# Reordering of the early key, query and value input pieces, a later Toeplitz table DMA, and a finer per-direction schedule for the RG-LRU steps

A Trainium2 kernel in raw Bass, reviewed for correctness before it was run.

## The reference

~~~python
import jax, jax.numpy as jnp
from jax import lax
import numpy as np
D_MODEL = 2048
BATCH = 1
SEQ = 256
DEPTH = 1
CTX_LEN = 256
GRID_W = 64
N_BRANCH = 4
BRANCH_W = D_MODEL // N_BRANCH
GROUP_W = 128
N_GROUPS = BRANCH_W // GROUP_W
N_IN_SLICES = 8
IN_W = N_IN_SLICES * BRANCH_W
POOL_WINDOWS = (2, 4, 8, 16)
CHUNK = 128
CONV_W = 4
LRU_C = 8.0
NA_HEADS = N_GROUPS
NA_HEAD_DIM = GROUP_W
NA_WIN_R = 8
NA_WIN_C = 16
D_FF = -(-(8 * D_MODEL) // (3 * 256)) * 256
EPS = 1e-6
NEG_INF = -1e30
kernel_name = "hybrid_pool_sgu_rglru_natten_gated_merge"
def rms_norm(x, g):
    xf = x.astype(jnp.float32)
    y = xf * lax.rsqrt(jnp.mean(xf * xf, axis=-1, keepdims=True) + EPS)
    return (y * g.astype(jnp.float32)).astype(x.dtype)
def layer_norm(x, g):
    xf = x.astype(jnp.float32)
    xc = xf - jnp.mean(xf, axis=-1, keepdims=True)
    y = xc * lax.rsqrt(jnp.mean(xc * xc, axis=-1, keepdims=True) + EPS)
    return (y * g.astype(jnp.float32)).astype(x.dtype)
def adaln(cond, w_mod, b_mod):
    m = (jax.nn.silu(cond) @ w_mod + b_mod).reshape(cond.shape[:-1] + (6, D_MODEL))
    return tuple(jnp.expand_dims(m[..., i, :], -2) for i in range(6))
def modulate(xn, shift, scale):
    return xn * (1.0 + scale) + shift
def heads(z):
    return z.reshape(z.shape[0], z.shape[1], NA_HEADS, NA_HEAD_DIM)
def block_diag_linear(z, w, b):
    B, L, _ = z.shape
    y = jnp.einsum('blgc,gcd->blgd', z.reshape(B, L, N_GROUPS, GROUP_W), w)
    return y.reshape(B, L, BRANCH_W) + b
def pool_branch(z, w_pool, pool_scale):
    B, L, _ = z.shape
    zf = z.astype(jnp.float32)
    cs = jnp.concatenate([jnp.zeros((B, 1, BRANCH_W), jnp.float32), jnp.cumsum(zf, axis=1)], axis=1)
    t = jnp.arange(L)
    outs = []
    for gi, w in enumerate(POOL_WINDOWS):
        lo = jnp.clip(t - w // 2, 0, L)
        hi = jnp.clip(t + w // 2, 0, L)
        sl = slice(gi * GROUP_W, (gi + 1) * GROUP_W)
        csg = cs[..., sl]
        mean = (csg[:, hi] - csg[:, lo]) / (hi - lo).astype(jnp.float32)[None, :, None]
        outs.append(mean - zf[..., sl])
    pooled = jnp.concatenate(outs, axis=-1).astype(z.dtype)
    y = jnp.einsum('blgc,gcd->blgd', pooled.reshape(B, L, N_GROUPS, GROUP_W), w_pool)
    return y.reshape(B, L, BRANCH_W) * pool_scale
def spatial_gating(u, v, ln_g, w_sp, b_sp):
    B, L, _ = v.shape
    vn = layer_norm(v, ln_g).reshape(B, L // CHUNK, CHUNK, N_GROUPS, GROUP_W)
    mixed = jnp.einsum('gpq,bnqgc->bnpgc', w_sp, vn) + b_sp.T[None, None, :, :, None]
    return u * mixed.reshape(B, L, BRANCH_W)
def centred_depthwise_conv(z, w, b):
    L = z.shape[1]
    left = CONV_W // 2
    zp = jnp.pad(z, ((0, 0), (left, CONV_W - 1 - left), (0, 0)))
    out = zp[:, 0:L] * w[0] + b
    for k in range(1, CONV_W):
        out = out + zp[:, k:k + L] * w[k]
    return out
def _affine_combine(lhs, rhs):
    a_l, b_l = lhs
    a_r, b_r = rhs
    return a_l * a_r, a_r * b_l + b_r
def rg_lru(z, w_r, b_r, w_i, b_i, lam, h0, reverse):
    r = jax.nn.sigmoid(block_diag_linear(z, w_r, b_r).astype(jnp.float32))
    i = jax.nn.sigmoid(block_diag_linear(z, w_i, b_i).astype(jnp.float32))
    log_a = -LRU_C * r * jax.nn.softplus(-lam.astype(jnp.float32))
    a = jnp.exp(log_a)
    b = jnp.sqrt(-jnp.expm1(2.0 * log_a)) * (i * z.astype(jnp.float32))
    a_cum, b_cum = lax.associative_scan(_affine_combine, (a, b), axis=1, reverse=reverse)
    return a_cum * h0[:, None, :] + b_cum
def neighbourhood_attention(q, k, v, k_ctx, v_ctx, rpb):
    B, L, H, Dh = q.shape
    rows = L // GRID_W
    wr = min(NA_WIN_R, rows)
    r_idx = jnp.arange(rows)
    key_rows = jnp.clip(r_idx - wr // 2, 0, rows - wr)[:, None] + jnp.arange(wr)[None, :]
    col = jnp.arange(GRID_W)
    col_start = jnp.clip(col - NA_WIN_C // 2, 0, GRID_W - NA_WIN_C)
    col_ok = (col[None, :] >= col_start[:, None]) & (col[None, :] < col_start[:, None] + NA_WIN_C)
    qg = q.reshape(B, rows, GRID_W, H, Dh)
    kg = k.reshape(B, rows, GRID_W, H, Dh)[:, key_rows]
    vg = v.reshape(B, rows, GRID_W, H, Dh)[:, key_rows]
    scale = Dh ** -0.5
    s_loc = jnp.einsum('brqhd,brjkhd->brhqjk', qg, kg).astype(jnp.float32) * scale
    d_row = key_rows - r_idx[:, None] + (NA_WIN_R - 1)
    d_col = jnp.clip(col[None, :] - col[:, None] + (NA_WIN_C - 1), 0, 2 * NA_WIN_C - 2)
    bias = rpb[:, d_row[:, None, :, None], d_col[None, :, None, :]]
    s_loc = s_loc + jnp.moveaxis(bias, 0, 1)[None].astype(jnp.float32)
    s_loc = jnp.where(col_ok[:, None, :], s_loc, NEG_INF).reshape(B, rows, H, GRID_W, wr * GRID_W)
    s_ctx = jnp.einsum('brqhd,bkhd->brhqk', qg, k_ctx).astype(jnp.float32) * scale
    p = jax.nn.softmax(jnp.concatenate([s_loc, s_ctx], axis=-1), axis=-1).astype(q.dtype)
    p_loc = p[..., :wr * GRID_W].reshape(B, rows, H, GRID_W, wr, GRID_W)
    p_ctx = p[..., wr * GRID_W:]
    out = jnp.einsum('brhqjk,brjkhd->brqhd', p_loc, vg) + jnp.einsum('brhqk,bkhd->brqhd', p_ctx, v_ctx)
    return out.reshape(B, L, H * Dh)
def context_attention(q, k, v):
    B, C, H, Dh = q.shape
    s = jnp.einsum('bqhd,bkhd->bhqk', q, k).astype(jnp.float32) * (Dh ** -0.5)
    p = jax.nn.softmax(s, axis=-1).astype(q.dtype)
    return jnp.einsum('bhqk,bkhd->bqhd', p, v).reshape(B, C, H * Dh)
def merge_branches(h, ys, w_branch, w_gate, w_out):
    merged = jax.nn.sigmoid(h @ w_gate[:, 0]) * (ys[0] @ w_branch[0])
    for n in range(1, N_BRANCH):
        merged = merged + jax.nn.sigmoid(h @ w_gate[:, n]) * (ys[n] @ w_branch[n])
    return merged @ w_out
def swiglu(h, w_g, w_u, w_d):
    return (jax.nn.silu(h @ w_g) * (h @ w_u)) @ w_d
def setup_inputs(seed: int = 0) -> dict:
    key = jax.random.key(seed)
    ks = jax.random.split(key, 32)
    f32 = jnp.float32
    D = D_MODEL
    def nrm(k, shape, std):
        return jax.random.normal(k, shape, f32) * std
    a_c = jax.random.uniform(ks[21], (DEPTH, 2, BRANCH_W), f32, 0.9, 0.999)
    a_base = a_c ** (1.0 / LRU_C)
    return {
        "x": nrm(ks[0], (BATCH, SEQ, D), 1.0),
        "c": nrm(ks[1], (BATCH, D), 1.0),
        "ctx": nrm(ks[2], (BATCH, CTX_LEN, D), 1.0),
        "c_ctx": nrm(ks[3], (D,), 1.0),
        "w_mod": nrm(ks[4], (DEPTH, D, 6 * D), 0.5 * D ** -0.5),
        "b_mod": nrm(ks[5], (DEPTH, 6 * D), 0.02),
        "g_mix": 1.0 + nrm(ks[6], (DEPTH, D), 0.02),
        "g_ffn": 1.0 + nrm(ks[7], (DEPTH, D), 0.02),
        "g_final": 1.0 + nrm(ks[8], (D,), 0.02),
        "w_in": nrm(ks[9], (DEPTH, D, IN_W), D ** -0.5),
        "w_pool": nrm(ks[10], (DEPTH, N_GROUPS, GROUP_W, GROUP_W), GROUP_W ** -0.5),
        "pool_scale": 1.0 + nrm(ks[11], (DEPTH, BRANCH_W), 0.1),
        "gmlp_ln_g": 1.0 + nrm(ks[12], (DEPTH, BRANCH_W), 0.02),
        "w_sp": nrm(ks[13], (DEPTH, N_GROUPS, CHUNK, CHUNK), CHUNK ** -0.5),
        "b_sp": 1.0 + nrm(ks[14], (DEPTH, N_GROUPS, CHUNK), 0.1),
        "conv_w": nrm(ks[15], (DEPTH, CONV_W, BRANCH_W), CONV_W ** -0.5),
        "conv_b": nrm(ks[16], (DEPTH, BRANCH_W), 0.02),
        "w_rg": nrm(ks[17], (DEPTH, 2, N_GROUPS, GROUP_W, GROUP_W), GROUP_W ** -0.5),
        "b_rg": nrm(ks[18], (DEPTH, 2, BRANCH_W), 0.1),
        "w_ig": nrm(ks[19], (DEPTH, 2, N_GROUPS, GROUP_W, GROUP_W), GROUP_W ** -0.5),
        "b_ig": nrm(ks[20], (DEPTH, 2, BRANCH_W), 0.1),
        "lru_lam": jnp.log(a_base) - jnp.log1p(-a_base),
        "rpb": nrm(ks[22], (DEPTH, NA_HEADS, 2 * NA_WIN_R - 1, 2 * NA_WIN_C - 1), 0.1),
        "w_branch": nrm(ks[23], (DEPTH, N_BRANCH, BRANCH_W, D), BRANCH_W ** -0.5),
        "w_gate": nrm(ks[24], (DEPTH, D, N_BRANCH, D), D ** -0.5),
        "w_out": nrm(ks[25], (DEPTH, D, D), D ** -0.5),
        "w_ffn_gate": nrm(ks[26], (DEPTH, D, D_FF), D ** -0.5),
        "w_ffn_up": nrm(ks[27], (DEPTH, D, D_FF), D ** -0.5),
        "w_ffn_down": nrm(ks[28], (DEPTH, D_FF, D), D_FF ** -0.5),
    }
def reference(x, c, ctx, c_ctx, w_mod, b_mod, g_mix, g_ffn, g_final, w_in, w_pool, pool_scale,
              gmlp_ln_g, w_sp, b_sp, conv_w, conv_b, w_rg, b_rg, w_ig, b_ig, lru_lam, rpb,
              w_branch, w_gate, w_out, w_ffn_gate, w_ffn_up, w_ffn_down):
    B = x.shape[0]
    for l in range(DEPTH):
        last = l == DEPTH - 1
        sh1, sc1, gt1, sh2, sc2, gt2 = adaln(c, w_mod[l], b_mod[l])
        csh1, csc1, cgt1, csh2, csc2, cgt2 = adaln(c_ctx, w_mod[l], b_mod[l])
        hx = modulate(rms_norm(x, g_mix[l]), sh1, sc1)
        hc = modulate(rms_norm(ctx, g_mix[l]), csh1, csc1)
        x_pool, x_u, x_v, x_lru, x_lg, x_q, x_k, x_val = jnp.split(hx @ w_in[l], N_IN_SLICES, axis=-1)
        c_pool, c_u, c_v, c_lru, c_lg, c_q, c_k, c_val = jnp.split(hc @ w_in[l], N_IN_SLICES, axis=-1)
        k_ctx, v_ctx = heads(c_k), heads(c_val)
        c_conv = centred_depthwise_conv(c_lru, conv_w[l], conv_b[l])
        h_zero = jnp.zeros((B, BRANCH_W), jnp.float32)
        hc_f = rg_lru(c_conv, w_rg[l, 0], b_rg[l, 0], w_ig[l, 0], b_ig[l, 0], lru_lam[l, 0], h_zero, False)
        hc_b = rg_lru(c_conv, w_rg[l, 1], b_rg[l, 1], w_ig[l, 1], b_ig[l, 1], lru_lam[l, 1], h_zero, True)
        y_pool = pool_branch(x_pool, w_pool[l], pool_scale[l])
        y_sgu = spatial_gating(x_u, x_v, gmlp_ln_g[l], w_sp[l], b_sp[l])
        x_conv = centred_depthwise_conv(x_lru, conv_w[l], conv_b[l])
        hx_f = rg_lru(x_conv, w_rg[l, 0], b_rg[l, 0], w_ig[l, 0], b_ig[l, 0], lru_lam[l, 0], hc_f[:, -1], False)
        hx_b = rg_lru(x_conv, w_rg[l, 1], b_rg[l, 1], w_ig[l, 1], b_ig[l, 1], lru_lam[l, 1], hc_b[:, 0], True)
        y_lru = (hx_f + hx_b).astype(x.dtype) * jax.nn.gelu(x_lg)
        y_na = neighbourhood_attention(heads(x_q), heads(x_k), heads(x_val), k_ctx, v_ctx, rpb[l])
        x_mixed = x + gt1 * merge_branches(hx, [y_pool, y_sgu, y_lru, y_na], w_branch[l], w_gate[l], w_out[l])
        if not last:
            yc_pool = pool_branch(c_pool, w_pool[l], pool_scale[l])
            yc_sgu = spatial_gating(c_u, c_v, gmlp_ln_g[l], w_sp[l], b_sp[l])
            yc_lru = (hc_f + hc_b).astype(ctx.dtype) * jax.nn.gelu(c_lg)
            yc_na = context_attention(heads(c_q), k_ctx, v_ctx)
            ctx = ctx + cgt1 * merge_branches(hc, [yc_pool, yc_sgu, yc_lru, yc_na], w_branch[l], w_gate[l], w_out[l])
            hc2 = modulate(rms_norm(ctx, g_ffn[l]), csh2, csc2)
            ctx = ctx + cgt2 * swiglu(hc2, w_ffn_gate[l], w_ffn_up[l], w_ffn_down[l])
        hx2 = modulate(rms_norm(x_mixed, g_ffn[l]), sh2, sc2)
        x = x_mixed + gt2 * swiglu(hx2, w_ffn_gate[l], w_ffn_up[l], w_ffn_down[l])
    return rms_norm(x, g_final)
_drawn_inputs = setup_inputs
def setup_inputs(seed=0):
    import zlib
    import numpy as np
    out = dict(_drawn_inputs(seed))
    spreads = {}
    factors = {'g_mix': 5.79,
     'g_ffn': 33.597,
     'g_final': 23.021,
     'pool_scale': 14.576,
     'gmlp_ln_g': 67.16,
     'b_sp': 14.015,
     'b_rg': 23.971,
     'b_ig': 20.673,
     'rpb': 200.0,
     'conv_b': 10.387}
    for name, (base, spread) in spreads.items():
        noise = np.random.default_rng([zlib.crc32(name.encode()), seed]).standard_normal(out[name].shape)
        drawn = base * np.exp(spread * noise) if base else spread * noise
        out[name] = __import__('jax').numpy.asarray(drawn.astype(out[name].dtype))
    for name, factor in factors.items():
        out[name] = (out[name] * factor).astype(out[name].dtype)
    return out
~~~

## The kernel before

This version passed the check below.

Parts that the change does not touch are left out, as marked.

~~~python
from contextlib import ExitStack
import numpy as np
import concourse.bass as bass
from concourse import mybir
F32 = mybir.dt.float32
F32R = mybir.dt.float32r
ALU = mybir.AluOpType
ACT = mybir.ActivationFunctionType
AX_X = mybir.AxisListType.X
P = 128
D = 2048
T = 256
KT = D // P
BW = 512
G4 = BW // P
NB = 4
DFF = 5632
FC = DFF // BW
RING = 4
PC = 2 * BW
GRID = 64
WIN_R, WIN_C = 8, 16
POOL_WINDOWS = (2, 4, 8, 16)
VALUE_BANKS = (6, 7, 4, 5)
PAD = 8
ZW = T + 2 * PAD
CONV = 4
LW = T + CONV
EPS = 1e-6
MASKED = -1e30
NDR = 7
PITCH = 128
CHUNKS, CW = 8, 2 * P
KIND_SLICE = {"keys": 6, "queries": 5, "values": 7}
INPUTS = [("keys", 0), ("queries", 0), ("keys", 1), ("queries", 1), ("values", 0), ("values", 1)]
INPUTS += [(("keys", "queries")[p % 2], p // 2) for p in range(4, 16)]
KEYS_1, VALUES_1, STARTED = 2, 5, 18
CHUNK_INPUTS = ((0,), (1, 2), (3, 4, 5), (6, 7), (8, 9), (10, 11), (12, 13), (14, 15))
INPUT_AT = ({6: (0,)}, {2: (1,), 6: (2,)}, {1: (3,), 4: (4,), 7: (5,)}, {2: (6,), 6: (7,)}, {2: (8,), 6: (9,)},
            {2: (10,), 6: (11,)}, {2: (12,), 6: (13,)}, {2: (14,), 6: (15,)})
DEAL = (None, (3, 3, 5, 3), (0, 8, 0, 10), (0, 8, 0, 8), (0, 8, 0, 8), (0, 8, 0, 8), (0, 8, 0, 7), (0, 7, 0, 7))
MOD_RING = 9
WIN0 = 0
MIX0 = WIN0 + 8 * 8
BLK = NB * 8 + NB * 2
OUT0 = MIX0 + 4 * BLK
FFN0 = OUT0 + 4 * 8
LOOP0 = FFN0 + 16
PRE0 = LOOP0 + (FC - 2) * 24
LAST0 = PRE0 + 24
ENDING = [(FC - 2, 0), (FC - 2, 1), (FC - 1, 0), (FC - 1, 1), (FC - 2, 2), (FC - 1, 2), (FC - 2, 3), (FC - 1, 3)]
S_POOL, S_U, S_V, S_LRU, S_LG, S_Q, S_K, S_VAL = range(8)
WIN_ORDER = (S_K, S_Q, S_VAL, S_LRU, S_POOL, S_V, S_U, S_LG)
PA_BMOD, PA_GMIX, PA_GFFN = 0, 96, 112
PB_PS, PB_CW, PB_CB, PB_BR, PB_BI, PB_LAM = 0, 4, 20, 24, 32, 40
PB_N = 48
CST_MASK, CST_N = 128, 192
ATT_A, ATT_B = 26, 43
POOL_AT = (52, 54, 56, 58)
SMALL_MM = 61
MOD2_0, EARLY, MOD_TILES = 24, 2, 3 * KT
MOD_AT = [[t for t in range(MOD_TILES) if 4 + t * 32 // MOD_TILES == w] for w in range(BLK)]
MOD_TURN_AT, MOD_READ_AT, MG_TURN_AT = (2, 17, 28), (6, 21, 32), 8
BRANCH = (0, 1, 3, 2)
LRU_AT = (66, 73, 80, 87)
class Own:
    def __init__(self, eng, sem):
        self.eng, self.sem, self.n, self.i, self.per = eng, sem, 0, None, 0
    def did(self, ins):
        ins.then_inc(self.sem, 1)
        self.n += 1
        return ins
    def wait(self, back=0):
        n = self.n - back
        self.eng.wait_ge(self.sem, n if self.i is None else n + self.i * self.per)
    def enter(self, i, first, per):
        self.i, self.per, self.n0 = i, per, self.n
        self.n -= first * per
    def leave(self, first, count):
        assert self.n + first * self.per - self.n0 == self.per, (self.n + first * self.per - self.n0, self.per)
        self.i = None
        self.n = self.n0 + count * self.per
def build(nc, x, c, ctx, c_ctx, w_mod, b_mod, g_mix, g_ffn, g_final, w_in, w_pool, pool_scale,
# ... lines 84 to 86 left out
    with ctxs:
        def sb(name, shape, dt=F32):
            return ctxs.enter_context(nc.sbuf_tensor(name, shape, dt))
        def sem(name):
            return ctxs.enter_context(nc.semaphore(name))
        RAW = sb("RAW", [P, RING, PC])
        HI = sb("HI", [P, RING, PC], F32R)
        LO = sb("LO", [P, RING, PC], F32R)
        H = sb("H", [P, 2, KT, 2, T], F32R)
        HX = H[:, 1, :, :, :]
        Y = H[:, 0, :, :, :]
        HID = H[:, 0, 0:G4, :, :]
        HIDL = H[:, 0, G4:2 * G4, :, :]
        SCF = sb("SCF", [P, 2, KT])
        CST = sb("CST", [P, CST_N])
        IDENT = CST[:, 0:P]
        PA = sb("PA", [P, P])
        PB = sb("PB", [P, PB_N])
# ... lines 105 to 108 left out
        EPSC = sb("EPSC", [P, 1])
        ST = sb("ST", [P, 64])
        LRC = sb("LRC", [P, 8, 8])
        MR = sb("MR", [P, 2, BW])
        ACCM = sb("ACCM", [P, 2, BW])
        ATT = sb("ATT", [P, 8704])
        XT = ATT[:, 0:8192].rearrange("p (s k t) -> p s k t", s=2, k=KT)
        PAROW = ATT[:, 8192:8320]
        PBROW = ATT[0:PB_N, 8320:8448]
        RP = ATT[0:NB * NDR, 8448:8576]
        KTT = ATT[:, 0:2048].rearrange("p (h t) -> p h t", h=G4)
        VAL = ATT[:, 2048:4096].rearrange("p (s n) -> p s n", s=4)
        QT = ATT[:, 4096:5120].rearrange("p (h t) -> p h t", h=G4)
        TB = ATT[:, 5120:6656].rearrange("p (h j n) -> p h j n", h=G4, j=6)
        PT = ATT[:, 6656:8704].rearrange("p (h j t) -> p h j t", h=2, j=4)
        S4 = ATT[:, 0:4096].rearrange("p (n e) -> p n e", n=NB)
        MG = ATT[:, 4096:8192].rearrange("p (f e) -> p f e", f=4)
        LT = ATT[:, 4096:8192].rearrange("p (u a e) -> p u a e", u=2, a=4)
        ACC = ATT[:, 0:4096].rearrange("p (n e) -> p n e", n=4)
        SG = ATT[:, 4096:5120]
        TG = ATT[:, 5120:6144]
        HD = ATT[:, 6144:7168]
        BR = sb("BR", [P, 12896])
        XTOK = BR[:, 0:8192].rearrange("p (s n) -> p s n", s=4)
        MROW = BR[:, 8192:8448]
        SHP = BR[:, 8704:9216].rearrange("p (k n) -> p k n", k=KT)
        RAWX = BR[:, 9216:12288].rearrange("p (s e) -> p s e", s=3)
        CROW = BR[0:2 * KT, 8192:8320]
        SCP = BR[:, 12288:12800].rearrange("p (k n) -> p k n", k=KT)
        PICK = BR[:, 12800:12804]
        KEYS_SUM = BR[:, 4096:6144]
        VALUES_SUM = BR[:, 6144:8192]
        LP = BR[:, 0:2080].rearrange("p (g s w) -> p g s w", g=G4, s=2)
        LG = BR[:, 2080:3104]
        RC = BR[:, 2080:3104].rearrange("p (g t) -> p g t", g=G4)
        U = BR[:, 3104:4128].rearrange("p (g t) -> p g t", g=G4)
        V = BR[:, 4128:5152].rearrange("p (s n) -> p s n", s=2)
        ZP = BR[:, 5152:6240].rearrange("p (g w) -> p g w", g=G4)
        Z = BR[:, 6240:7264].rearrange("p (b e) -> p b e", b=2)
        YF = BR[:, 7264:8288].rearrange("p (g t) -> p g t", g=G4)
        PR = BR[:, 6240:8288].rearrange("p (u e) -> p u e", u=4)
        SW = BR[:, 8288:11360].rearrange("p (m n) -> p m n", m=24)
        WSPT = BR[:, 11360:11872].rearrange("p (g n) -> p g n", g=G4)
        LNG = BR[:, 11872:12384]
        BSP = BR[:, 12384:12896]
        HS = BR[:, 11360:11616]
        XM = BR[:, 0:4096].rearrange("p (s n) -> p s n", s=2)
        HF = BR[:, 4096:8192].rearrange("p (k t) -> p k t", k=KT)
        DIAG = BR[:, 4096:6144].rearrange("p (k n) -> p k n", k=KT)
        ACCG = BR[:, 4096:6144].rearrange("p (m n) -> p m n", m=4)
        MR4 = BR[:, 8192:10240].rearrange("p (s e) -> p s e", s=4)
        ACCB = BR[:, 10368:11904].rearrange("p (s e) -> p s e", s=3)
        JUNK = ATT[:, 8192:8704]
        TMP = ATT[:, 7168:8192].rearrange("p (s n) -> p s n", s=2)
        DG = ATT[:, 7168:7424].rearrange("p (s n) -> p s n", s=2)
        GROW = (MR[:, 0, :], MR[:, 1, :], ACCM[:, 0, :], ACCM[:, 1, :])
        GROWS = (MR.rearrange("p s e -> p (s e)"), ACCM.rearrange("p s e -> p (s e)"))
        GFB = BR[:, 10368:12416]
        ONES = BR[:, 10240:10240 + P]
        OTOK = ATT[:, 0:4096].rearrange("p (n s e) -> p n s e", n=4, s=2)
        ps = ctxs.enter_context(nc.psum_tensor("ps", [P, 8, BW], F32))
# ... lines 170 to 182 left out
        toeplitz = nc.dram_tensor("toeplitz_rows", [NB * NDR * GRID * PITCH], F32, kind="Internal").ap()
# ... lines 184 to 189 left out
        S = {}
# ... lines 191 to 203 left out
        def _(sp):
# ... lines 205 to 212 left out
            def input_piece(p):
# ... lines 214 to 217 left out
                sp.dma_start(RAW[:, p % RING, :].rearrange("p (t n) -> p t n", t=2), v_in[:, q, :, col:col + BW])\
                    .then_inc(landed[p % RING], 16)
            def piece(p, j, view, q, col):
                sp.wait_ge(lo_done, p + 1)
                sp.dma_start(RAW[:, j % RING, :].rearrange("p (t n) -> p t n", t=2),
                             view[:, q, :, bass.ds(col, BW)]).then_inc(landed[j % RING], 16)
            sp.dma_start(CROW[0:KT, :], c[0].rearrange("(a n) -> a n", n=P)).then_inc(s("crow_in"), 16)
            sp.dma_start(CROW[KT:2 * KT, :], c_ctx.rearrange("(a n) -> a n", n=P)).then_inc(s("crow_in"), 16)
# ... lines 226 to 258 left out
            with sp.Fori(1, FC - 1) as m:
# ... lines 260 to 262 left out
                for j in range(8):
                    sp.wait_ge(lo_done, base + 8 + j + 1)
                    sp.dma_start(RAW[:, j % RING, :].rearrange("p (t n) -> p t n", t=2),
                                 v_fd[:, bass.ds(m * 2 - 2 + j % 2, 1), :, j // 2 * BW:j // 2 * BW + BW])\
                        .then_inc(landed[j % RING], 16)
                for j in range(8):
                    piece(base + 16 + j, j, v_fu, j, m * BW)
# ... lines 270 to 285 left out
        @block.gpsimd
        def _(pool):
            rows = [(PAROW, 0, b_mod[0].rearrange("(a n) -> a n", n=P)),
                    (PAROW, PA_GMIX, g_mix[0].rearrange("(a n) -> a n", n=P)),
# ... lines 290 to 296 left out
]
            for dst, r0, src in rows:
                n = src.shape[0]
                pool.dma_start(dst[r0:r0 + n, :], src).then_inc(s("rows_in"), 16)
            pool.wait_ge(s("rp_zero"), 1)
            for h in range(NB):
                pool.dma_start(RP[h * NDR:(h + 1) * NDR, 48:48 + 2 * WIN_C - 1],
                               rpb[0, h, WIN_R - 4:WIN_R - 4 + NDR, :]).then_inc(s("rp_in"), 16)
            pool.wait_ge(s("rp_in"), 16 * NB)
            pool.dma_start(toeplitz.rearrange("(r c m) -> r c m", r=NB * NDR, c=GRID),
                           RP.unsqueeze(1).to_broadcast([NB * NDR, GRID, PITCH])).then_inc(s("toeplitz_out"), 16)
            pool.wait_ge(s("h_free"), 1)
            pool.wait_ge(s("toeplitz_out"), 16)
            for half in range(2):
                for h in range(NB):
                    src = bass.AP(toeplitz.tensor, (h * NDR + 1 - half) * GRID * PITCH + GRID - 1,
                                  [[PITCH - 1, GRID], [GRID * PITCH, 6], [1, GRID]])
                    pool.dma_start(TB[half * GRID:(half + 1) * GRID, h, :, :], src).then_inc(s("tb_in"), 16)
            for i, (m0, src) in enumerate(((0, w_pool[0]), (4, w_sp[0]), (8, w_rg[0].rearrange("a g p n -> (a g) p n")),
                                           (16, w_ig[0].rearrange("a g p n -> (a g) p n")))):
                n = src.shape[0]
                pool.dma_start(SW[:, m0:m0 + n, :], src.rearrange("m p n -> p m n")).then_inc(s("small_in"), 16)
            pool.dma_start(LNG, gmlp_ln_g.to_broadcast([P, BW])).then_inc(s("small_in"), 16)
            pool.dma_start(BSP, b_sp.rearrange("a g n -> a (g n)").to_broadcast([P, BW])).then_inc(s("small_in"), 16)
            pool.dma_start(RC.rearrange("p g t -> p (g t)"), rc.rearrange("(a n) -> a n", a=1).to_broadcast([P, 4 * T]))\
                .then_inc(s("small_in"), 16)
            def mod_group(g, slots, ring, landed):
                for k in range(KT):
                    pool.wait_ge(s("mod_used"), g * KT + (k + 3 - ring))
                    pool.dma_start(slots[:, k % ring, :], w_mod[0, k * P:(k + 1) * P, bass.ds(2 * D + g * BW, BW)])\
                        .then_inc(s(f"{landed}{k % ring}"), 16)
            with pool.Fori(0, EARLY) as g:
                mod_group(g, MR, 2, "mod_landed")
            pool.wait_ge(s("branches_made"), 1)
            with pool.Fori(EARLY, 9) as g:
                mod_group(g, MR4, 4, "mod4_landed")
            for t in range(2):
                pool.dma_start(XM[:, t, :], x[0, t * P:(t + 1) * P, :]).then_inc(s("x_again"), 16)
            with pool.Fori(9, 16) as g:
                mod_group(g, MR4, 4, "mod4_landed")
            pool.wait_ge(s("mod_read"), 12)
            pool.dma_start(GFB, g_final.rearrange("(a n) -> a n", a=1).to_broadcast([P, D])).then_inc(s("gfb_in"), 16)
            pool.wait_ge(s("xm_new"), 5)
            for half in range(2):
                pool.dma_start(GROWS[half], b_mod[:, 5 * D + half * 2 * BW:5 * D + (half + 1) * 2 * BW].to_broadcast([P, 2 * BW]))\
                    .then_inc(s("bias_in"), 16)
        @block.scalar
        def _(act):
            own = Own(act, own_a)
            def high(base4, j):
                act.wait_ge(landed[j % RING], base4 * 16 + 16 * (j // 4 + 1))
                act.wait_ge(used, base4 * 4 + j + 1)
                act.activation(HI[:, j % RING, :], RAW[:, j % RING, :], ACT.Copy).then_inc(hi_done, 1)
            act.wait_ge(s("consts_set"), 1)
            act.wait_ge(s("c_turned"), 1)
# ... lines 352 to 362 left out
            def rows_columns(k):
                for b in (4 * k, 4 * k + 2):
                    act.wait_ge(s("x_turned"), b + 1)
                    act.activation(XT[:, b // 8, b % 4 * 4:b % 4 * 4 + 4, b // 4 % 2 * P:b // 4 % 2 * P + P],
                                   ps[:, b % 4, :].rearrange("p (k t) -> p k t", k=4), ACT.Copy).then_inc(s("xt_act"), 1)
            def partial_sums(dst, last):
                act.wait_ge(used, last + 1 + 4)
                for b in range(4):
# ... lines 371 to 374 left out
                act.activation(ATT[:, k * D:(k + 1) * D], XTOK[:, k, :], ACT.Square, accum_out=ST[:, k:k + 1])\
                    .then_inc(s("ssq"), 1)
                act.wait_ge(s("ssq"), k + 1)
                act.activation(ST[:, 4 + k:5 + k], ST[:, k:k + 1], ACT.Sqrt, bias=EPSC[:, 0:1], scale=1.0 / D).then_inc(s("rms"), 1)
                if k:
                    rows_columns(k - 1)
            rows_columns(3)
            for ch in range(CHUNKS):
                for p in CHUNK_INPUTS[ch]:
                    high(0, p)
                act.wait_ge(s("mod1_used"), 8 * ch + 8)
                if ch:
                    act.wait_ge(s("mod1_turned"), ch)
                act.activation(MROW, ps[:, 6, 0:CW], ACT.Copy).then_inc(s("mrow"), 1)
                if ch == 2:
                    partial_sums(KEYS_SUM, KEYS_1)
                elif ch == 3:
                    partial_sums(VALUES_SUM, VALUES_1)
                act.wait_ge(s("mod1_read"), ch + 1)
                input_tiles(ch)
            high(0, 16)
            high(0, 17)
            def evac_win(n):
                sl = WIN_ORDER[n]
                if sl != S_LRU:
                    act.wait_ge(used, STARTED + 4 if n == 1 else 8 * n + 8 + 4)
                if n < 2:
                    act.wait_ge(s("h_lo"), 2 * 8)
                if sl == S_Q:
                    i = act.activation(flat(ATT[:, 4096:5120]), pair(4), ACT.Copy, scale=float(P) ** -0.5)
                elif sl == S_LRU:
                    for g in range(G4):
                        if g < 3:
# ... lines 408 to 411 left out
                        if g < 3:
                            i.then_inc(s("lru_banks"), 1)
                elif sl == S_POOL:
                    for b in range(2):
                        i = act.activation(ZP[:, 2 * b:2 * b + 2, PAD:PAD + T],
                                           ps[:, b, :].rearrange("p (g t) -> p g t", g=2), ACT.Copy)
                elif sl == S_V:
                    i = act.activation(V, pair(2), ACT.Copy)
                elif sl == S_U:
                    i = act.activation(flat(BR[:, 3104:4128]), pair(0), ACT.Copy)
                else:
# ... lines 423 to 425 left out
            def gate(f, n, b):
                act.wait_ge(used, f * BLK + (MIX0 + 8 * n + 8 + 4))
                if not isinstance(f, int):
                    act.wait_ge(s("merge_add"), f * 4 + (n + 1 - 4))
                elif n == 0:
                    act.wait_ge(s("att_out"), 4)
                elif n == 3:
                    act.wait_ge(s("gelu_made"), 1)
                act.activation(flat(S4[:, n, :]), pair(b), ACT.Sigmoid).then_inc(s("gate_read"), 1)
            def straight(w):
# ... lines 436 to 475 left out
                        act.activation(Y[:, g, 0, :], ps[:, 4 + g // 2, g % 2 * T:g % 2 * T + T], ACT.Copy,
                                       scale=PB[:, PB_PS + g:PB_PS + g + 1]).then_inc(s("pool_hi"), 1)
                if w == SMALL_MM + 5:
                    act.wait_ge(s("sgu_float"), 1)
                    act.activation(Y[:, 4:8, 0, :], YF, ACT.Copy).then_inc(s("sgu_hi"), 1)
                if w == 70:
                    act.wait_ge(s("gelu_arg"), 1)
                    act.activation(S4[:, 3, :], S4[:, 3, :], ACT.Sigmoid, scale=2.0 * (2.0 / np.pi) ** 0.5).then_inc(s("gelu_sig"), 1)
                for g in range(G4):
                    if w == LRU_AT[g] + 4:
                        for d in range(2):
                            n = 2 * g + d
                            act.wait_ge(s("lru_mm"), n + 1)
                            if g:
                                act.wait_ge(s("lru_scan"), 2 * g - 1 + d)
                            else:
                                act.wait_ge(s("att_out"), 4)
                            col = d * 4 + g
                            act.activation(LT[:, d, 0, :], ps[:, 4 + 2 * d, :], ACT.Sigmoid, bias=PB[:, PB_BR + col:PB_BR + col + 1]).then_inc(s("lru_r"), 1)
                            act.activation(LT[:, d, 1, :], ps[:, 5 + 2 * d, :], ACT.Sigmoid, bias=PB[:, PB_BI + col:PB_BI + col + 1]).then_inc(s("lru_i"), 1)
                    if w == LRU_AT[g] + 5:
                        for d in range(2):
                            n = 2 * g + d
                            col = d * 4 + g
                            act.wait_ge(s("lru_r"), n + 1)
                            act.activation(LT[:, d, 2, :], LT[:, d, 0, :], ACT.Tanh, scale=LRC[:, 6, col:col + 1]).then_inc(s("lru_t"), 1)
                            act.activation(LT[:, d, 3, :], LT[:, d, 0, :], ACT.Exp, scale=LRC[:, 7, col:col + 1]).then_inc(s("lru_e"), 1)
                    if w == LRU_AT[g] + 8:
                        for d in range(2):
                            act.wait_ge(s("lru_w"), 2 * g + d + 1)
                            act.activation(LT[:, d, 2, :], LT[:, d, 2, :], ACT.Sqrt).then_inc(s("lru_s"), 1)
                    if w == LRU_AT[g] + 11:
                        act.wait_ge(s("lru_float"), g + 1)
                        act.activation(Y[:, 8 + g, 0, :], HS, ACT.Copy).then_inc(s("lru_hi"), 1)
                if w in (75, 83, 91, 98):
                    gate(0, (w - 74) // 8, 2 * ((w - 74) // 8 % 2))
            for w in range(STARTED, 104):
                high((WIN0 + w) // 4, w % 4)
                straight(w)
            with act.Fori(1, 4) as f:
                for w in range(BLK):
                    high(f * (BLK // 4) + (MIX0 + w) // 4, w % 4)
                    if w in (11, 19, 27, 35):
                        n = (w - 11) // 8
# ... lines 520 to 636 left out
        def _(dve):
            own = Own(dve, own_v)
            tt, ts, stt = dve.tensor_tensor, dve.tensor_scalar, dve.scalar_tensor_tensor
            def low(p, j):
                dve.wait_ge(hi_done, p + 1)
                tt(LO[:, j % RING, :], RAW[:, j % RING, :], HI[:, j % RING, :], ALU.subtract).then_inc(lo_done, 1)
            dve.memset(EPSC[:, :], EPS).then_inc(lo_done, 1)
            dve.memset(ST[:, 57:58], 0.0).then_inc(lo_done, 1)
# ... lines 645 to 661 left out
            def mod1_columns(ch):
# ... lines 663 to 671 left out
                stt(A1[:, k:k + n, :], MC1[:, KT + k:KT + k + n, :], 1.0,
                    PA[:, PA_GMIX + k:PA_GMIX + k + n].unsqueeze(2).to_broadcast([P, n, 2]), ALU.add, ALU.mult)\
                    .then_inc(s("mod1_read"), 1)
                dve.wait_ge(s("mod1_read"), ch + 1)
            def input_float(q):
                if q == 0:
# ... lines 678 to 691 left out
            for k in range(4):
                dve.wait_ge(s("rms"), k + 1)
                own.did(dve.reciprocal(ST[:, 4 + k:5 + k], ST[:, 4 + k:5 + k])); own.wait()
                ts(XTOK[:, k, :], XTOK[:, k, :], ST[:, 4 + k:5 + k], None, ALU.mult).then_inc(s("rows_scaled"), 1)
                if k:
                    rows_columns(k - 1)
            rows_columns(3)
            dve.wait_ge(s("params_turned"), 1)
            own.did(dve.tensor_copy(PA[:, :], ps[:, 4, 0:P]))
            own.did(dve.tensor_copy(PB[:, :], ps[:, 5, 0:PB_N]))
            own.wait()
            dve.memset(ST[:, 51:52], 0.0).then_inc(s("params"), 1)
            for ch in range(CHUNKS):
                for p in CHUNK_INPUTS[ch]:
                    low(p, p % RING)
                mod1_columns(ch)
                input_float(ch)
                input_low(ch)
            low(16, 16 % RING)
            low(17, 17 % RING)
            dve.memset(ST[:, 52:53], 0.0).then_inc(s("h_free"), 1)
            own.did(dve.memset(LP[:, :, :, 0:2], 0.0))
            own.did(dve.memset(LP[:, :, :, 2 + T:LW], 0.0))
            def split_low(hi_sem, n, lo, src, hi_ap, done):
                dve.wait_ge(s(hi_sem), n)
                tt(lo, src, hi_ap, ALU.subtract).then_inc(s(done), 1)
            def mod_tile(g, k, acc):
# ... lines 719 to 727 left out
                else:
                    i = ts(acc, src, SCF[:, 0, k:k + 1], None, ALU.mult)
                i.then_inc(s("mod_used"), 1)
            def mod_columns(g, bank):
# ... lines 732 to 736 left out
            def straight(w):
                if w == 18:
                    dve.wait_ge(used, STARTED - 1 + 4)
                    dve.wait_ge(s("partial_set"), 4)
                    for b in range(4):
                        i = tt(KTT[:, b, :], ps[:, b, :], KEYS_SUM[:, b * BW:(b + 1) * BW], ALU.add)
                    i.then_inc(s("keys_set"), 1)
                if w == 27:
                    dve.wait_ge(used, 8 * 3 + 4)
                    dve.wait_ge(s("partial_set"), 8)
                    values = VALUES_SUM.rearrange("p (s n) -> p s n", s=4)
                    tt(VAL[:, 0:2, :], pair(6), values[:, 0:2, :], ALU.add)
                    tt(VAL[:, 2:4, :], pair(4), values[:, 2:4, :], ALU.add).then_inc(s("values_set"), 1)
                    dve.wait_ge(s("values_set"), 1)
                    own.did(dve.memset(ZP[:, :, 0:PAD], 0.0))
# ... lines 752 to 756 left out
                if w == 20:
                    dve.wait_ge(s("explam"), 1)
                    own.did(ts(LRC[:, 2, :], LRC[:, 1, :], 2.0, None, ALU.add)); own.wait()
                    own.did(dve.reciprocal(LRC[:, 2, :], LRC[:, 2, :])); own.wait()
                    own.did(tt(LRC[:, 2, :], LRC[:, 2, :], LRC[:, 1, :], ALU.mult)); own.wait()
                    own.did(tt(LRC[:, 3, :], LRC[:, 2, :], LRC[:, 2, :], ALU.mult)); own.wait()
                    own.did(ts(LRC[:, 4, :], LRC[:, 3, :], 1.0 / 17, 1.0 / 15, ALU.mult, ALU.add)); own.wait()
                    for d in (13, 11, 9, 7, 5, 3, 1):
                        own.did(tt(LRC[:, 4, :], LRC[:, 4, :], LRC[:, 3, :], ALU.mult)); own.wait()
                        own.did(ts(LRC[:, 4, :], LRC[:, 4, :], 1.0 / d, None, ALU.add)); own.wait()
                    own.did(stt(LRC[:, 4, :], LRC[:, 4, :], 2.0, LRC[:, 2, :], ALU.mult, ALU.mult)); own.wait()
                    own.did(ts(LRC[:, 5, :], PB[:, PB_LAM:PB_LAM + 8], -1.0, 0.0, ALU.mult, ALU.max)); own.wait()
# ... lines 769 to 775 left out
                for half, w0 in enumerate((ATT_A, ATT_B)):
# ... lines 777 to 783 left out
                    if w == w0 + 6:
# ... lines 785 to 788 left out
                        for u in range(4):
                            ts(PR[:, u, :], PR[:, u, :], ST[:, 12 + u:13 + u], None, ALU.mult).then_inc(s("probs"), 1)
                    if w == w0 + 17:
                        for hh in range(2):
# ... lines 793 to 847 left out
                    dve.wait_ge(s("sgu_mm"), 1)
                    for t in range(2):
                        own.did(tt(YF[:, :, t * P:t * P + P], ps[:, 6 + t, :].rearrange("p (g t) -> p g t", g=4),
                                   BSP.rearrange("p (g t) -> p g t", g=4), ALU.add))
                    own.wait()
                    tt(YF, YF, U, ALU.mult).then_inc(s("sgu_float"), 1)
                if w == SMALL_MM + 6:
                    split_low("sgu_hi", 1, Y[:, 4:8, 1, :], YF, Y[:, 4:8, 0, :], "sgu_lo")
                for g in range(G4):
                    if w == LRU_AT[g] + 6:
                        z = Z[:, g % 2, :]
                        for d in range(2):
                            n = 2 * g + d
                            R, I, TH, EA = (LT[:, d, k, :] for k in range(4))
                            dve.wait_ge(s("lru_i"), n + 1)
                            own.did(tt(I, I, z, ALU.mult))
                            dve.wait_ge(s("lru_e"), n + 1)
                            own.did(stt(TH, EA, 1.0, TH, ALU.add, ALU.mult)); own.wait()
                            stt(TH, EA, 1.0, TH, ALU.add, ALU.mult).then_inc(s("lru_w"), 1)
                    if w in (LRU_AT[g] + 9, LRU_AT[g] + 10):
                        for d in (w - LRU_AT[g] - 9,):
                            n = 2 * g + d
                            R, I, TH, EA = (LT[:, d, k, :] for k in range(4))
                            dve.wait_ge(s("lru_s"), n + 1)
                            own.did(tt(I, TH, I, ALU.mult)); own.wait()
                            if d == 0:
                                dve.tensor_tensor_scan(R, EA, I, 0.0, ALU.mult, ALU.add).then_inc(s("lru_scan"), 1)
                            else:
                                own.did(dve.tensor_tensor_scan(R[:, 0:T][:, ::-1], EA[:, 0:T][:, ::-1], I[:, 0:T][:, ::-1],
                                                               0.0, ALU.mult, ALU.add))
                                own.wait()
                                dve.tensor_tensor_scan(R[:, T:2 * T][:, ::-1], EA[:, T:2 * T][:, ::-1], I[:, T:2 * T][:, ::-1],
                                                       R[:, 0:1], ALU.mult, ALU.add).then_inc(s("lru_scan"), 1)
                    if w == LRU_AT[g] + 10:
                        dve.wait_ge(s("lru_scan"), 2 * g + 2)
                        if g:
                            dve.wait_ge(s("lru_lo"), g)
                        own.did(tt(HS, LT[:, 0, 0, T:2 * T], LT[:, 1, 0, T:2 * T], ALU.add)); own.wait()
                        tt(HS, HS, LG[:, g * T:g * T + T], ALU.mult).then_inc(s("lru_float"), 1)
                    if w == LRU_AT[g] + 12:
                        split_low("lru_hi", g + 1, Y[:, 8 + g, 1, :], HS, Y[:, 8 + g, 0, :], "lru_lo")
                if w + 3 in LRU_AT:
                    g = LRU_AT.index(w + 3)
                    z = Z[:, g % 2, :].rearrange("p (s t) -> p s t", s=2)
                    dve.wait_ge(s("win_read"), 2)
                    if g == 0:
                        dve.wait_ge(s("pooled"), 1)
                    if g >= 2:
                        dve.wait_ge(s("lru_w"), 2 * (g - 1))
# ... lines 897 to 904 left out
            def merge(f, n, b):
# ... lines 906 to 908 left out
                if n == 0:
                    if not isinstance(f, int):
                        dve.wait_ge(s("mg_turned"), f)
                    tt(m, pair(b), flat(S4[:, n, :]), ALU.mult).then_inc(s("merge_read"), 1)
                    dve.wait_ge(s("merge_read"), f * 4 + (n + 1))
                    dve.memset(ST[:, 54:55], 0.0).then_inc(s("merge_add"), 1)
                else:
# ... lines 916 to 918 left out
                    tt(m, m, flat(S4[:, n, :]), ALU.add).then_inc(s("merge_add"), 1)
            for w in range(STARTED, 104):
                low(WIN0 + w, w % 4)
                straight(w)
                if w in (101, 103):
# ... lines 924 to 1001 left out
            def rstd_diagonal(t):
                dve.wait_ge(s("rms2"), t + 1)
                own.did(dve.reciprocal(ST[:, 24 + t:25 + t], ST[:, 24 + t:25 + t])); own.wait()
                ts(DG[:, t, :], IDENT, ST[:, 24 + t:25 + t], None, ALU.mult).then_inc(s("rstd_diag"), 1)
            def h2_odd(u):
                q, tokens, _, odd = h2_unit(u)
# ... lines 1008 to 1123 left out
            def last_rows(t):
# ... lines 1125 to 1139 left out
                for n in (1, 2, 3):
                    ts(OTOK[:, n, t, :], OTOK[:, n, t, :], ST[:, 10 + t:11 + t], None, ALU.mult).then_inc(s("rows_dve"), 1)
            for t in range(2):
                last_rows(t)
        @block.tensor
        def _(pe):
            mm = pe.matmul
            def turn(o, src, start=True):
                n = src.shape[0]
                return mm(o, src, IDENT[0:n, 0:n], start=start, stop=True, is_transpose=True, skip_group_check=True)
            def rows3(o, wh, wl, xh, xl, first, last):
                mm(o, wh, xh, start=first, stop=False, skip_group_check=True)
                mm(o, wh, xl, start=False, stop=False, skip_group_check=True)
                return mm(o, wl, xh, start=False, stop=last, skip_group_check=True)
            def ready(p):
                pe.wait_ge(lo_done, p + 1 + 4)
            def weights(j, t, f):
                a = slice(t * BW + f * P, t * BW + f * P + P)
                return HI[:, j % RING, a], LO[:, j % RING, a]
# ... lines 1159 to 1178 left out
            def banks(b):
                return lambda f: (ps[:, b + f, :], True)
            def both(k):
                return H[:, :, k, 0, :], H[:, :, k, 1, :]
            def only_x(k):
# ... lines 1184 to 1217 left out
            def mod1_turn(ch):
# ... lines 1219 to 1221 left out
                else:
                    pe.wait_ge(s("mod1_read"), ch)
                for k in range(2):
                    a = 64 + 4 * (2 * ch + k)
                    m = mm(ps[:, 7, a:a + 4], MROW[:, k * P:(k + 1) * P], PICK, start=True, stop=True, skip_group_check=True)
                m.then_inc(s("mod1_turned"), 1)
            def input_units():
                for p, (kind, q) in enumerate(INPUTS):
                    ready(p)
                    for t in range(2):
                        k = 2 * q + t
                        pe.wait_ge(s("h_lo"), k + 1)
                        for f in range(4):
                            if kind == "keys":
                                if k == 4:
                                    pe.wait_ge(s("partial_set"), 4 + f + 1)
                                i = rows3(ps[:, f, :], *weights(p, t, f), *both(k), k in (0, 4), k in (3, KT - 1))
                            elif kind == "values":
                                if k == 0:
                                    pe.wait_ge(s("partial_set"), f + 1)
                                i = rows3(ps[:, f, :], *turned_tokens(k, f), HI[:, p % RING, t * BW:(t + 1) * BW],
                                          LO[:, p % RING, t * BW:(t + 1) * BW], k == 0, k == 3)
                            else:
                                o, opens = halves(4)(f)
                                i = rows3(o, *weights(p, t, f), *only_x(k), k == 0 and opens, k == KT - 1)
                            if t == 1 and f == 3:
                                i.then_inc(used, 1)
# ... lines 1249 to 1262 left out
            mod1_turn(0)
            for ch in range(1, CHUNKS):
                for i in range(4):
                    mod_unit(ch, i)
                    deal(DEAL[ch][i])
                mod1_turn(ch)
            for _ in work:
# ... lines 1270 to 1365 left out
            for n, sl in enumerate(WIN_ORDER):
                if n < 2:
                    continue
                if n == 2:
                    pe.wait_ge(s("mrow"), CHUNKS)
                    pe.wait_ge(s("mod1_read"), CHUNKS)
                if n == 3:
                    pe.wait_ge(s("keys_set"), 1)
# ... lines 1374 to 1594 left out
_INS = ['x', 'c', 'ctx', 'c_ctx', 'w_mod', 'b_mod', 'g_mix', 'g_ffn', 'g_final', 'w_in', 'w_pool', 'pool_scale',
        'gmlp_ln_g', 'w_sp', 'b_sp', 'conv_w', 'conv_b', 'w_rg', 'b_rg', 'w_ig', 'b_ig', 'lru_lam', 'rpb',
        'w_branch', 'w_gate', 'w_out', 'w_ffn_gate', 'w_ffn_up', 'w_ffn_down']
def shape_constants():
# ... lines 1599 to 1603 left out
    cst[:, CST_MASK:CST_MASK + GRID] = np.tile(np.where(ok, 0.0, MASKED), (2, 1))
# ... lines 1605 to 1607 left out
def kernel(**inputs):
# ... lines 1609 to 1613 left out
    for name, a in [(n, inputs[n]) for n in _INS] + [("cst", cst), ("rc", rc)]:
        a = np.ascontiguousarray(a)
        arrays[f"in_{name}"] = a
        args.append(nc.dram_tensor(f"in_{name}", a.shape, mybir.dt.from_np(a.dtype), kind="ExternalInput").ap())
    args.append(nc.dram_tensor("out_0", (1, T, D), F32, kind="ExternalOutput").ap())
# ... lines 1619 to 1622 left out
~~~

## The change

The change evens out engine load in two phases of the kernel. In the input phase the first keys partial sum now covers one piece instead of two. The values pieces move forward behind it, the tensor engine is dealt more work in chunks 1 and 2, and the Toeplitz DMA is held until six modulation chunks have been read. In the RG-LRU phase the two scan directions are handled in separate slots on ScalarE and VectorE rather than back to back. Activations and scans then interleave with the weight hi/lo splitting instead of stalling it.

~~~diff
--- before.py
+++ after.py
@@ -31,15 +31,15 @@
 NDR = 7
 PITCH = 128
 CHUNKS, CW = 8, 2 * P
 KIND_SLICE = {"keys": 6, "queries": 5, "values": 7}
-INPUTS = [("keys", 0), ("queries", 0), ("keys", 1), ("queries", 1), ("values", 0), ("values", 1)]
+INPUTS = [("keys", 0), ("queries", 0), ("values", 0), ("values", 1), ("queries", 1), ("keys", 1)]
 INPUTS += [(("keys", "queries")[p % 2], p // 2) for p in range(4, 16)]
-KEYS_1, VALUES_1, STARTED = 2, 5, 18
-CHUNK_INPUTS = ((0,), (1, 2), (3, 4, 5), (6, 7), (8, 9), (10, 11), (12, 13), (14, 15))
-INPUT_AT = ({6: (0,)}, {2: (1,), 6: (2,)}, {1: (3,), 4: (4,), 7: (5,)}, {2: (6,), 6: (7,)}, {2: (8,), 6: (9,)},
+KEYS_1, VALUES_1, STARTED = 0, 3, 18
+CHUNK_INPUTS = ((0,), (1, "keys", 2), (3, 4, 5, "values"), (6, 7), (8, 9), (10, 11), (12, 13), (14, 15))
+INPUT_AT = ({6: (0,)}, {2: (1,), 5: (2,), 7: (3,)}, {3: (4,), 6: (5,)}, {2: (6,), 6: (7,)}, {2: (8,), 6: (9,)},
             {2: (10,), 6: (11,)}, {2: (12,), 6: (13,)}, {2: (14,), 6: (15,)})
-DEAL = (None, (3, 3, 5, 3), (0, 8, 0, 10), (0, 8, 0, 8), (0, 8, 0, 8), (0, 8, 0, 8), (0, 8, 0, 7), (0, 7, 0, 7))
+DEAL = (None, (3, 5, 8, 8), (0, 8, 0, 12), (0, 8, 0, 8), (0, 8, 0, 8), (0, 8, 0, 8), (0, 8, 0, 7), (0, 9, 0, 2))
 MOD_RING = 9
 WIN0 = 0
 MIX0 = WIN0 + 8 * 8
 BLK = NB * 8 + NB * 2
@@ -302,8 +302,9 @@
             for h in range(NB):
                 pool.dma_start(RP[h * NDR:(h + 1) * NDR, 48:48 + 2 * WIN_C - 1],
                                rpb[0, h, WIN_R - 4:WIN_R - 4 + NDR, :]).then_inc(s("rp_in"), 16)
             pool.wait_ge(s("rp_in"), 16 * NB)
+            pool.wait_ge(s("mod1_read"), CHUNKS - 2)
             pool.dma_start(toeplitz.rearrange("(r c m) -> r c m", r=NB * NDR, c=GRID),
                            RP.unsqueeze(1).to_broadcast([NB * NDR, GRID, PITCH])).then_inc(s("toeplitz_out"), 16)
             pool.wait_ge(s("h_free"), 1)
             pool.wait_ge(s("toeplitz_out"), 16)
@@ -380,17 +381,18 @@
                     rows_columns(k - 1)
             rows_columns(3)
             for ch in range(CHUNKS):
                 for p in CHUNK_INPUTS[ch]:
-                    high(0, p)
+                    if p == "keys":
+                        partial_sums(KEYS_SUM, KEYS_1)
+                    elif p == "values":
+                        partial_sums(VALUES_SUM, VALUES_1)
+                    else:
+                        high(0, p)
                 act.wait_ge(s("mod1_used"), 8 * ch + 8)
                 if ch:
                     act.wait_ge(s("mod1_turned"), ch)
                 act.activation(MROW, ps[:, 6, 0:CW], ACT.Copy).then_inc(s("mrow"), 1)
-                if ch == 2:
-                    partial_sums(KEYS_SUM, KEYS_1)
-                elif ch == 3:
-                    partial_sums(VALUES_SUM, VALUES_1)
                 act.wait_ge(s("mod1_read"), ch + 1)
                 input_tiles(ch)
             high(0, 16)
             high(0, 17)
@@ -481,10 +483,10 @@
                 if w == 70:
                     act.wait_ge(s("gelu_arg"), 1)
                     act.activation(S4[:, 3, :], S4[:, 3, :], ACT.Sigmoid, scale=2.0 * (2.0 / np.pi) ** 0.5).then_inc(s("gelu_sig"), 1)
                 for g in range(G4):
-                    if w == LRU_AT[g] + 4:
-                        for d in range(2):
+                    if w in (LRU_AT[g] + 4, LRU_AT[g] + 5):
+                        for d in (w - LRU_AT[g] - 4,):
                             n = 2 * g + d
                             act.wait_ge(s("lru_mm"), n + 1)
                             if g:
                                 act.wait_ge(s("lru_scan"), 2 * g - 1 + d)
@@ -492,20 +494,20 @@
                                 act.wait_ge(s("att_out"), 4)
                             col = d * 4 + g
                             act.activation(LT[:, d, 0, :], ps[:, 4 + 2 * d, :], ACT.Sigmoid, bias=PB[:, PB_BR + col:PB_BR + col + 1]).then_inc(s("lru_r"), 1)
                             act.activation(LT[:, d, 1, :], ps[:, 5 + 2 * d, :], ACT.Sigmoid, bias=PB[:, PB_BI + col:PB_BI + col + 1]).then_inc(s("lru_i"), 1)
-                    if w == LRU_AT[g] + 5:
-                        for d in range(2):
+                    if w in (LRU_AT[g] + 6, LRU_AT[g] + 7):
+                        for d in (w - LRU_AT[g] - 6,):
                             n = 2 * g + d
                             col = d * 4 + g
                             act.wait_ge(s("lru_r"), n + 1)
                             act.activation(LT[:, d, 2, :], LT[:, d, 0, :], ACT.Tanh, scale=LRC[:, 6, col:col + 1]).then_inc(s("lru_t"), 1)
                             act.activation(LT[:, d, 3, :], LT[:, d, 0, :], ACT.Exp, scale=LRC[:, 7, col:col + 1]).then_inc(s("lru_e"), 1)
-                    if w == LRU_AT[g] + 8:
-                        for d in range(2):
+                    if w in (LRU_AT[g] + 8, LRU_AT[g] + 9):
+                        for d in (w - LRU_AT[g] - 8,):
                             act.wait_ge(s("lru_w"), 2 * g + d + 1)
                             act.activation(LT[:, d, 2, :], LT[:, d, 2, :], ACT.Sqrt).then_inc(s("lru_s"), 1)
-                    if w == LRU_AT[g] + 11:
+                    if w == LRU_AT[g] + 12:
                         act.wait_ge(s("lru_float"), g + 1)
                         act.activation(Y[:, 8 + g, 0, :], HS, ACT.Copy).then_inc(s("lru_hi"), 1)
                 if w in (75, 83, 91, 98):
                     gate(0, (w - 74) // 8, 2 * ((w - 74) // 8 % 2))
@@ -702,9 +704,10 @@
             own.wait()
             dve.memset(ST[:, 51:52], 0.0).then_inc(s("params"), 1)
             for ch in range(CHUNKS):
                 for p in CHUNK_INPUTS[ch]:
-                    low(p, p % RING)
+                    if p not in ("keys", "values"):
+                        low(p, p % RING)
                 mod1_columns(ch)
                 input_float(ch)
                 input_low(ch)
             low(16, 16 % RING)
@@ -853,20 +856,20 @@
                     tt(YF, YF, U, ALU.mult).then_inc(s("sgu_float"), 1)
                 if w == SMALL_MM + 6:
                     split_low("sgu_hi", 1, Y[:, 4:8, 1, :], YF, Y[:, 4:8, 0, :], "sgu_lo")
                 for g in range(G4):
-                    if w == LRU_AT[g] + 6:
+                    if w in (LRU_AT[g] + 7, LRU_AT[g] + 8):
                         z = Z[:, g % 2, :]
-                        for d in range(2):
+                        for d in (w - LRU_AT[g] - 7,):
                             n = 2 * g + d
                             R, I, TH, EA = (LT[:, d, k, :] for k in range(4))
                             dve.wait_ge(s("lru_i"), n + 1)
                             own.did(tt(I, I, z, ALU.mult))
                             dve.wait_ge(s("lru_e"), n + 1)
                             own.did(stt(TH, EA, 1.0, TH, ALU.add, ALU.mult)); own.wait()
                             stt(TH, EA, 1.0, TH, ALU.add, ALU.mult).then_inc(s("lru_w"), 1)
-                    if w in (LRU_AT[g] + 9, LRU_AT[g] + 10):
-                        for d in (w - LRU_AT[g] - 9,):
+                    if w in (LRU_AT[g] + 9, LRU_AT[g] + 11):
+                        for d in ((w - LRU_AT[g] - 9) // 2,):
                             n = 2 * g + d
                             R, I, TH, EA = (LT[:, d, k, :] for k in range(4))
                             dve.wait_ge(s("lru_s"), n + 1)
                             own.did(tt(I, TH, I, ALU.mult)); own.wait()
@@ -877,15 +880,15 @@
                                                                0.0, ALU.mult, ALU.add))
                                 own.wait()
                                 dve.tensor_tensor_scan(R[:, T:2 * T][:, ::-1], EA[:, T:2 * T][:, ::-1], I[:, T:2 * T][:, ::-1],
                                                        R[:, 0:1], ALU.mult, ALU.add).then_inc(s("lru_scan"), 1)
-                    if w == LRU_AT[g] + 10:
+                    if w == LRU_AT[g] + 11:
                         dve.wait_ge(s("lru_scan"), 2 * g + 2)
                         if g:
                             dve.wait_ge(s("lru_lo"), g)
                         own.did(tt(HS, LT[:, 0, 0, T:2 * T], LT[:, 1, 0, T:2 * T], ALU.add)); own.wait()
                         tt(HS, HS, LG[:, g * T:g * T + T], ALU.mult).then_inc(s("lru_float"), 1)
-                    if w == LRU_AT[g] + 12:
+                    if w == LRU_AT[g] + 13:
                         split_low("lru_hi", g + 1, Y[:, 8 + g, 1, :], HS, Y[:, 8 + g, 0, :], "lru_lo")
                 if w + 3 in LRU_AT:
                     g = LRU_AT.index(w + 3)
                     z = Z[:, g % 2, :].rearrange("p (s t) -> p s t", s=2)
@@ -1232,11 +1235,11 @@
                         k = 2 * q + t
                         pe.wait_ge(s("h_lo"), k + 1)
                         for f in range(4):
                             if kind == "keys":
-                                if k == 4:
+                                if k == 2:
                                     pe.wait_ge(s("partial_set"), 4 + f + 1)
-                                i = rows3(ps[:, f, :], *weights(p, t, f), *both(k), k in (0, 4), k in (3, KT - 1))
+                                i = rows3(ps[:, f, :], *weights(p, t, f), *both(k), k in (0, 2), k in (1, KT - 1))
                             elif kind == "values":
                                 if k == 0:
                                     pe.wait_ge(s("partial_set"), f + 1)
                                 i = rows3(ps[:, f, :], *turned_tokens(k, f), HI[:, p % RING, t * BW:(t + 1) * BW],
~~~

## The check

The check is the build for the chip, then a run in the instruction-level simulator with its race detector on. The run must end, and the outputs must be finite and agree with the reference within bounds. The ways it can end:

A. it passes
B. a data race: two accesses to the same memory (SBUF, PSUM or DRAM) that nothing orders, a PSUM bank conflict among them
C. a semaphore race: a wait that different increments can meet, or an increment or clear that is not ordered with a wait and can change what the wait sees
D. deadlock or hang: instructions wait on each other for ever, whether the build finds the cycle, the simulator stops, or the run times out
E. NaN or inf turns up in an output or on the way
F. wrong values: finite, but they differ from the reference by more than the check allows
G. a read of memory that was never written or still holds another tile's data, or an access out of bounds
H. the build refuses the kernel: no space, an operand or instruction that the hardware rules do not allow, or a check of the builder such as low-precision accumulation
I. the chip stops the program with an error

## The review, before the run

**Input phase: banks and sums.** Piece 0 (keys, k=0,1) closes banks 0-3.
- ScalarE's `partial_sums(KEYS_SUM, KEYS_1)` waits `used` ≥ 5, which is piece 0 with the offset of 4.
- Values (pieces 2, 3) open each bank after `partial_set` ≥ f+1. Keys reopen at `k == 2` after `partial_set` ≥ 4+f+1.
- The flags `k in (0, 2)` and `k in (1, KT - 1)` match the split, and KTT still adds KEYS_SUM to banks 0-3. Safe.

KEYS_SUM and VALUES_SUM overlay XTOK rows 2 and 3. The `used` wait puts these writes behind PE's row turns. Safe.

**Input phase: deadlock.** There appear to be eight units per piece, so cumulative deals are 24, 44, 60, 76, 92, 107, 118.
- Chunk 1 ends with piece 2, needing only k ≤ 1. Piece 0 completes at 3+5=8 units, before ScalarE's `high(0, 2)` is needed.
- Chunk 2 ends inside piece 5 at k=2. Piece 3 is complete at unit 32, so the values sum can run before keys reopen.
- Chunks 3 to 7 reach at most k=5, 7, 9, 11, 13, always the chunks already finished.
- Each `high(0, p)` needs piece p-4 used, which the deals satisfy. RAW reuse at the new `INPUT_AT` positions needs `low(p-4)`, which comes earlier. No cycle.

**Pool wait.** `mod1_read` has VectorE as its only visible incrementer and reaches 8. The wait for 6 is satisfiable, and nothing visible in those chunks needs the Toeplitz DMA. RP is not overwritten in between. Safe.

**LRU counts.** `lru_r`, `lru_i`, `lru_t`, `lru_e`, `lru_w`, `lru_s` and `lru_scan` still rise in order n=2g+d. Each consumer sits in the same slot as its producer or later: exp at +6/+7, VectorE at +7/+8, sqrt at +8/+9, scans at +9/+11. HS reuse is guarded by `lru_lo`. Z reuse is guarded by `lru_w` ≥ 2(g-1).

**LRU buffer reuse: least trust.** LT is single-buffered over g, and `LRU_AT = (66, 73, 80, 87)` has a spacing of 7. Group g's slot +4 is therefore group g-1's slot +11.
- In that slot ScalarE writes `LT[:, 0, 0, :]` and `LT[:, 0, 1, :]` for group g, d=0. Its guard is `act.wait_ge(s("lru_scan"), 2 * g - 1 + d)`, i.e. only the d=0 scan of g-1.
- The last reader of the old `LT[:, 0, 0, T:2 * T]` is `tt(HS, LT[:, 0, 0, T:2 * T], LT[:, 1, 0, T:2 * T], ALU.add)` on VectorE. It runs at g-1's slot +11, after the d=1 scan.

Previously the lo/hi hand-off supplied the missing edge. ScalarE ran `act.wait_ge(s("lru_float"), g + 1)` for g-1 at +11. The loop over g is ascending, so that wait preceded group g's sigmoids in the same w. Now it sits at +12, one slot after the d=0 sigmoids. The d=1 sigmoids, also at +12, remain protected.

With numbers, at w=77 (g=1):
- ScalarE waits `lru_mm` ≥ 3 and `lru_scan` ≥ 1, then overwrites R of direction 0.
- VectorE at w=77 waits `lru_s` ≥ 2, runs the two reverse scans, then reads R of direction 0 for group 0.

The streaming semaphores cannot order these. ScalarE has issued `high` only through piece 77, so VectorE can have finished at most `low(77)`, and the HS add follows that `low`. PE's `lru_mm` for g=1 needs z, written at w=70. A hidden PE wait on `lru_float` would be a rescue, and PE has no reason to have one. The same pair recurs at w=84 and w=91.

This is an unordered ScalarE write against a VectorE read in SBUF. The detector should report it before any output comparison; without the detector it could give wrong LRU sums.

**Tail.** The last `lru_lo` moves to w=100. The visible VectorE merges at 101 and 103 come later, and MG's overlay of LT follows VectorE's wait for `lru_scan` ≥ 8. Numerics are otherwise unchanged.

Chances: A 6%, B 86%, C 2%, D 3%, E 0.5%, F 1.5%, G 0.5%, H 0.3%, I 0.2%.
Forecast: B.

## The result

The version failed with a data race.

~~~text
RaceCondition: Single-core race (core 0)
READ(ATT) without proper synchronization with prior op WRITE(ATT) which is Activation instruction #196, but this READ is only synchronized with Activation instructions through #195.
Prior Instruction I-1934 : ACT Activation wait:S[lru_scan]>=1 out=[dt.float32@ATT_set+4096:[[8704, 128], [1, 512]]] in=[dt.float32@ps_set+2048:[[4096, 128], [1, 512]], dt.float32@PB_set+25:[[48, 128], [1, 1]], 1, 0] func=ActivationFunctionType.Sigmoid  update:S[lru_r]++1
Current Instruction I-3606 : DVE TensorTensor wait:S[lru_scan]>=2 out=[dt.float32@BR_set+11360:[[12896, 128], [1, 256]]] in=[dt.float32@ATT_set+4352:[[8704, 128], [1, 256]], dt.float32@ATT_set+6400:[[8704, 128], [1, 256]]] op=AluOpType.add  update:S[dve_own]++1
~~~

## The repair

A later version passed the same check. Against the failing version:

~~~diff
--- before.py
+++ after.py
@@ -478,20 +478,20 @@
                         act.activation(Y[:, g, 0, :], ps[:, 4 + g // 2, g % 2 * T:g % 2 * T + T], ACT.Copy,
                                        scale=PB[:, PB_PS + g:PB_PS + g + 1]).then_inc(s("pool_hi"), 1)
                 if w == SMALL_MM + 5:
                     act.wait_ge(s("sgu_float"), 1)
                     act.activation(Y[:, 4:8, 0, :], YF, ACT.Copy).then_inc(s("sgu_hi"), 1)
                 if w == 70:
                     act.wait_ge(s("gelu_arg"), 1)
                     act.activation(S4[:, 3, :], S4[:, 3, :], ACT.Sigmoid, scale=2.0 * (2.0 / np.pi) ** 0.5).then_inc(s("gelu_sig"), 1)
                 for g in range(G4):
-                    if w in (LRU_AT[g] + 4, LRU_AT[g] + 5):
-                        for d in (w - LRU_AT[g] - 4,):
+                    if w in (LRU_AT[g] + 5, LRU_AT[g] + 6):
+                        for d in (w - LRU_AT[g] - 5,):
                             n = 2 * g + d
                             act.wait_ge(s("lru_mm"), n + 1)
                             if g:
                                 act.wait_ge(s("lru_scan"), 2 * g - 1 + d)
                             else:
                                 act.wait_ge(s("att_out"), 4)
                             col = d * 4 + g
                             act.activation(LT[:, d, 0, :], ps[:, 4 + 2 * d, :], ACT.Sigmoid, bias=PB[:, PB_BR + col:PB_BR + col + 1]).then_inc(s("lru_r"), 1)
                             act.activation(LT[:, d, 1, :], ps[:, 5 + 2 * d, :], ACT.Sigmoid, bias=PB[:, PB_BI + col:PB_BI + col + 1]).then_inc(s("lru_i"), 1)
~~~

## Why

**What collides.** `LT` is one buffer used again by every channel group g. `LRU_AT = (66, 73, 80, 87)` has a spacing of 7, so slot +4 of group g is slot +11 of group g-1. For g=1 that is w=77.

At w=77 ScalarE writes `LT[:, 0, 0, :]`, direction 0 of group 1. Its only guard against the older data is `act.wait_ge(s("lru_scan"), 2 * g - 1 + d)`, which is `lru_scan` ≥ 1. One increment means only that group 0's forward scan is done.

At w=77 VectorE still has to do group 0's reverse scans. After them it runs `tt(HS, LT[:, 0, 0, T:2 * T], LT[:, 1, 0, T:2 * T], ALU.add)`, which reads that forward result.

**The tool's numbers.**
- The prior instruction reads `PB_set+25`. `PB_BR` is 24, so col = 1 = d*4+g, giving g=1 and d=0. Its wait `S[lru_scan]>=1` agrees, as does `ps_set+2048`, bank 4. It writes ATT columns 4096 to 4607.
- The current instruction waits `S[lru_scan]>=2`, which is 2*g+2 with g=0. It reads from 4352, `LT[:, 0, 0, T:2 * T]`, inside that write, and from 6400, `LT[:, 1, 0, T:2 * T]`.

VectorE is synchronised only through the Activation just before this write. That fits `low(77)` waiting on `high(77)`, which ScalarE issues earlier in the same slot. Which instruction #195 is cannot be settled, because parts of `straight` are left out.

**Why the version before passed.** Both sigmoids stood at +4 behind the same weak guard. The copy to `Y[:, 8 + g, 0, :]`, with its `act.wait_ge(s("lru_float"), g + 1)`, stood at +11. In `for g in range(G4)` group 0 comes first. At w=77 ScalarE therefore waited for `lru_float` ≥ 1 before group 1's sigmoids. `lru_float` is incremented by the multiply after the HS add, with `own.wait()` between them, so it covers the read.

The change moved that copy to +12 and the HS add to +11, but left the d=0 sigmoids at +4. The edge then came one slot too late. The d=1 sigmoids, at +5, still fell in the same w as the copy and behind it. The pattern recurs for groups 2 and 3 at w=84 and 91; the run shows only the first case.

**The repair.** It moves the sigmoids to +5 and +6. Group 1's d=0 sigmoids are now at w=78, which is slot +12 of group 0. Group 0's loop turn comes first, so the `lru_float` wait precedes them again, and d=1 follows at w=79.

Both changed lines are needed. The first moves the slots, and the `- 5` in the second keeps d at 0 and 1. No line of the repair is unrelated.

This is a cure: a completion semaphore raised after the read is waited on before the overwrite, on the engine that overwrites. Consumers still follow. The d=0 tanh at +6 comes after the d=1 sigmoids in code, and VectorE starts at +7.

The `lru_scan` guard is unchanged and still too weak by itself. The ordering rests on 5 + 7 = 12 and on the ascending g loop. A wait on `lru_float` ≥ g in the d=0 sigmoid branch would state it directly (not run).

The repair leaves the input-phase reorder and the later Toeplitz DMA alone, and the repaired version passes, so neither needed a fix for this check.

## On a chip

It can do harm on a chip: if ScalarE's sigmoid lands before VectorE's add, the sum takes group 1's gate in place of group 0's forward scan, giving wrong finite values with no error. The architecture overview of the Trainium skill says the engines run in parallel and that unsynchronised access to the same memory is a real hazard. No chip run is shown, so how often the order would go wrong is not settled.

## The review in hindsight

The review was right in letter, place and mechanism. The deciding step was to turn slot offsets into one time axis: "Group g's slot +4 is therefore group g-1's slot +11." It then compared what `lru_scan` ≥ 1 proves with the last reader of `LT[:, 0, 0, T:2 * T]`, rather than with the last writer.

The second useful step was asking what had protected the old version. It found the `lru_float` wait at +11 and saw that moving it to +12 put it after the d=0 sigmoids. It also tested whether the `high`/`low` stream could order the pair by accident, and showed that it cannot, since the HS add follows `low(77)`. The tool's operands match the predicted pair at g=1, d=0 exactly.

It left one possible rescue open, a PE wait on `lru_float` in lines left out. The run closed that. No real flaw in the argument shows.

## What to carry to other kernels

When a software-pipelined schedule is shifted, put all engines' slots on one axis with the group spacing, and recheck each single buffer: the next group's overwrite against the last reader of the previous group. A wait met by a producer's increment does not by itself cover a reader issued after that increment on the producer's engine. Before moving a wait, list every overwrite that it orders merely by standing earlier in the instruction stream, since such an edge can disappear without the overwrite's own guard being edited.
